# A change to a kernel

A Trainium2 kernel in raw Bass. Each change is traced through the code before it is run; then its result is given, and at the end why.

## The inputs

From the reference program:

~~~python
D_MODEL = 2048
BATCH = 1
SEQ = 256
DEPTH = 1
A_HEADS = 16
A_KV_HEADS = 4
A_HEAD_DIM = 64
A_GROUP = A_HEADS // A_KV_HEADS
WINDOW = 128
A_BLOCK = 128
A_Q_WIDTH = A_HEADS * A_HEAD_DIM
A_KV_WIDTH = A_KV_HEADS * A_HEAD_DIM
N_BUCKETS = 32
MAX_DISTANCE = 128
B_HEADS = 4
B_KEY_DIM = 128
B_VAL_DIM = 256
B_QK_WIDTH = B_HEADS * B_KEY_DIM
B_V_WIDTH = B_HEADS * B_VAL_DIM
B_GATE_RANK = 16
B_GATE_TAU = 16.0
B_CHUNK = 64
D_FF = -(-(8 * D_MODEL) // (3 * 256)) * 256
EPS = 1e-6
NEG_INF = -1e30
IN_SPLITS = (A_Q_WIDTH, A_KV_WIDTH, A_KV_WIDTH,
             B_QK_WIDTH, B_QK_WIDTH, B_V_WIDTH, B_GATE_RANK, B_V_WIDTH,
             D_MODEL, D_MODEL)
IN_WIDTH = sum(IN_SPLITS)
CHUNK = 64
Q_BLOCK = 128
ROPE_THETA = 500000.0
N_MEM = 256
MLA_HEADS = 8
MLA_NOPE = 128
MLA_ROPE = 64
MLA_V = 128
MLA_Q_LORA = 512
MLA_KV_LORA = 256
DSA_HEADS = 8
DSA_HEAD_DIM = 128
DSA_ROT = DSA_HEAD_DIM // 4
IDX_HEADS = 16
IDX_DIM = 64
IDX_ROT = IDX_DIM // 4
TOPK_MAX = 256
X_HEADS = 4
def setup_inputs(seed=0):
    out = dict(first_inputs(seed))
    for name, value in second_inputs(seed + 1).items():
        if name != "x":
            out[name + "_2"] = value
    return out
def setup_inputs(seed=0):
    import zlib
    import numpy as np
    out = dict(_drawn_inputs(seed))
    spreads = {}
    factors = {'sinks': 4.952,
     'gla_norm_g': 3.458,
     'g_cq_2': 8.0,
     'g_ckv_2': 8.0,
     'g_cross_2': 8.0,
     'g_mem_2': 8.0,
     'g_mlp_2': 9.563,
     'g_final_2': 7.934}
    for name, (base, spread) in spreads.items():
        noise = np.random.default_rng([zlib.crc32(name.encode()), seed]).standard_normal(out[name].shape)
        drawn = base * np.exp(spread * noise) if base else spread * noise
        out[name] = __import__('jax').numpy.asarray(drawn.astype(out[name].dtype))
    for name, factor in factors.items():
        out[name] = (out[name] * factor).astype(out[name].dtype)
    return out
~~~

## The kernel

This version passes the check below. Parts that the changes do not touch are left out, as marked.

~~~python
from contextlib import ExitStack
import numpy as np
import concourse.bass as bass
from concourse import mybir
F32 = mybir.dt.float32
F32R = mybir.dt.float32r
I32 = mybir.dt.int32
ALU = mybir.AluOpType
ACT = mybir.ActivationFunctionType
X = mybir.AxisListType.X
P = 128
SEQ, D = 256, 2048
NT = SEQ // P
DC = D // P
EPS = 1e-6
NEG = -1e30
RING = 4
LEAD = RING - 1
CK = 2
COLS = 512
A_HEADS, A_KV, A_DIM = 16, 4, 64
G_HEADS, G_KEY, G_VAL, G_RANK, CHUNK = 4, 128, 256, 16, 64
M_HEADS, M_NOPE, M_ROPE, M_VAL = 8, 128, 64, 128
S_HEADS, S_DIM, S_ROT = 8, 128, 32
I_HEADS, I_DIM, I_ROT = 16, 64, 16
TOPK = 64
TWO_PI = 2 * np.pi
TWO_PI_PARTS = (6.28125, float(np.float16(TWO_PI - 6.28125)), float(TWO_PI - 6.28125 - float(np.float16(TWO_PI - 6.28125))))
PI_BELOW = float(np.nextafter(np.float32(np.pi), np.float32(0)))
ROUND = 1.5 * 2.0 ** 23
C_HEADS, C_DIM = 4, 128
D_FF1, D_FF2 = 5632, 8192
IN1_GLOW = 3 * COLS + 4 * COLS
IN1_OBG = IN1_GLOW + G_RANK
IN1_GA = IN1_OBG + G_HEADS * G_VAL
IN1_GB = IN1_GA + D
IN2_CQ, IN2_CKV, IN2_QD = 0, 512, 832
IN2_QI = IN2_QD + 3 * S_HEADS * S_DIM
IN2_KI = IN2_QI + I_HEADS * I_DIM
C_IDENT, C_TRI, C_REST, C_CAUSAL, C_ZERO, C_CMASK, C_IND, C_FREQ, C_HOT = 0, 128, 256, 384, 512, 640, 768, 770, 802
C_BIASW = 384
C_END = C_HOT + C_BIASW
def constants():
    c = np.zeros((P, C_END), np.float32)
    s, t = np.arange(P)[:, None], np.arange(P)[None, :]
    same = s // CHUNK == t // CHUNK
    c[:, C_IDENT:C_IDENT + P] = s == t
    c[:, C_TRI:C_TRI + P] = (same & (s <= t)) / 16.0
    c[:, C_REST:C_REST + P] = (same & (s > t)) / 16.0
    c[:, C_CAUSAL:C_CAUSAL + P] = same & (s <= t)
    c[:, C_CMASK:C_CMASK + P] = np.where(t // CHUNK <= s // CHUNK, 0.0, NEG)
    c[:, C_IND:C_IND + 2] = (s // CHUNK == np.arange(2)[None]) / 16.0
    half = M_ROPE // 2
    c[:, C_FREQ:C_FREQ + half] = (500000.0 ** (-np.arange(half) / half)).astype(np.float32)
    dist = 255 - np.arange(C_BIASW)
    d = np.maximum(dist, 0)
    large = 16 + (np.log(np.maximum(d, 1).astype(np.float32) / 16) / np.float32(np.log(8.0)) * 16).astype(np.int32)
    bucket = np.where(d < 16, d, np.minimum(large, 31))
    seen = (dist >= 0) & (dist < 128)
    for m in range(C_BIASW):
        if seen[m]:
            c[bucket[m], C_HOT + m] = 1.0
        else:
            c[32, C_HOT + m] = NEG
    return c
TRANSPOSES = {
}
def xp(name, src, col, width, n, dst, idx, mode):
    TRANSPOSES[name] = (src, col, width, n, dst, idx, mode)
for j in range(4):
    xp(f"mem{j}", "mem", 512 * j, 128, 4, "memT", 4 * j, "gain")
    xp(f"u{j}", "u", 512 * j, 128, 4, "xT", 4 * j, "split")
    xp(f"aq{j}", "qkva", 256 * j, 64, 4, "aqT", 4 * j, "act" if j % 2 else "dve")
    xp(f"merged{j}", "merged", 512 * j, 128, 4, "xT", 4 * j, "split")
xp("ak", "qkva", 1024, 64, 4, "akT", 0, "act")
for j in range(2):
    xp(f"ya{j}", "qkva", 512 * j, 128, 4, "yT", 4 * j, "split")
    xp(f"yb{j}", "gla", 512 * j, 128, 4, "yT", 8 + 4 * j, "split")
xp("glow", "glow", 0, 16, 1, "glowT", 0, "dve")
# ... lines 80 to 97 left out
for name, src, i0 in (("hid0", "hb0", 0), ("glu6", "hb0", 20), ("glu5", "hb0", 16), ("relu6", "hb1", 20),
                      ("relu4", "hb1", 12)):
    xp(name, src, 0, 128, 4, "hT", i0, "split")
xp("co", "cqo", 0, 128, 4, "coT", 0, "split")
def attention_groups():
    groups = []
    for kind, heads in (("A", A_HEADS), ("M", M_HEADS), ("S", S_HEADS), ("C", C_HEADS)):
        for t in range(NT):
            for h in range(0, heads, 2):
                groups.append((kind, t, h, SEQ if t or kind == "C" else P))
    return groups
GROUPS = attention_groups()
GROUP0 = {k: [g[0] for g in GROUPS].index(k) for k in "AMSC"}
NGROUPS = {k: sum(g[0] == k for g in GROUPS) for k in "AMSC"}
def attention_slots(kind):
    a, n = GROUP0[kind], NGROUPS[kind]
    slots = []
    for j in range(n + 2):
        slot = [("scores", a + j)] if j < n else []
        if 0 <= j - 1 < n:
            slot.append(("probs_T", a + j - 1))
        if 0 <= j - 2 < n:
            slot.append(("output", a + j - 2))
        slots.append(slot)
    return slots
NORM_OF = {"w_k_cross_2": 0, "w_v_cross_2": 0, "w_in": 1, "w_ffn_gate": 2, "w_ffn_up": 2, "w_in_2": 4, "w_q_cross_2": 5,
           "w_up_2": 6}
def make_block(w, k0, kc, c0, n, lhs, l0, evac, arg=0, needs=()):
    return dict(w=w, k0=k0, kc=kc, c0=c0, n=n, lhs=lhs, l0=l0, evac=evac, arg=arg, needs=needs, norm=NORM_OF.get(w))
def tiles_in(b):
    return -(-b["kc"] // CK)
def block_steps(*args, **kw):
    b = make_block(*args, **kw)
    return [("tile", b, k) for k in range(tiles_in(b))] + [("evac", b, (0, 1))]
def both(name):
    return [("T", name, t) for t in range(NT)]
def weave(dense, slots, every):
    out, slots, n = [], list(slots), 0
    for s in dense:
        out.append(s)
        if s[0] == "tile":
            n += 1
            if n % every == 0 and slots:
                out += slots.pop(0)
    for s in slots:
        out += s
    return out
def pieces_of_norm(n, j, ts=(0, 1)):
    return [s for t in ts for s in (("ssq", n, j, t), ("gained", n, j, t))]
def after_tiles(steps, placed):
    return [x for s in steps for x in [s] + (placed.get(s[2], []) if s[0] == "tile" else [])]
def into_norm(n, blocks, turns):
    out = []
    for j, b in enumerate(blocks):
        if b is None:
            continue
        steps = [("tile", b, k) for k in range(tiles_in(b))] + [("evac", b, (0, 1))]
        out += after_tiles(steps, {k: both(f"u{i}") for (jj, k), i in turns.items() if jj == j}) + pieces_of_norm(n, j)
    return out
def out_of_norm(n, first, whole=None):
    tiles = [("tile", first, k) for k in range(whole or tiles_in(first))]
    return after_tiles(tiles, {0: [("rstd", n, 0), ("rstd", n, 1)], 2: both("u3")}) + (
        [] if whole else [("evac", first, (0, 1))])
U_NEEDS = ("u0", "u1", "u2", "u3")
def schedule():
    S = []
    mem_k = make_block("w_k_cross_2", 0, DC, 0, 512, "memT", 0, "ckv", 0, ("mem0", "mem1", "mem2", "mem3"))
    S += [("gain_T",)]
    for t in range(NT):
        T = [("T", f"mem{j}", t) for j in range(4)]
# ... lines 168 to 280 left out
def hidden_needs(name, n):
    return (None,) * (n - 1) + (name,)
UNIT_STEPS = ("T", "probs_T", "bias_row", "gate_z", "gate_sum", "gate_rest", "gate_decay", "state", "gla_att",
# ... lines 284 to 289 left out
        kind = s[0]
        at = dict(c, nth=seen.get(kind, 0))
        seen[kind] = at["nth"] + 1
        if kind in ("tile", "part"):
# ... lines 294 to 324 left out
        elif kind in ("rstd", "c_norm", "gla_norm"):
# ... lines 326 to 330 left out
        elif kind in UNIT_STEPS:
# ... lines 332 to 343 left out
        elif kind in ("swiglu_up", "relu2_up"):
# ... lines 345 to 363 left out
def build(nc, t_in, out):
    SCHEDULE, TILES, LAST_UNIT, SHAPES = schedule()
    ctx = ExitStack()
    with ctx:
        def sem(name):
            return ctx.enter_context(nc.semaphore(name))
        base = (nc.sbuf_base + 63) // 64 * 64
        top = [base]
        def put(name, shape, dt=F32, at=None):
            size = 4 * int(np.prod(shape[1:]))
            off = top[0] if at is None else at
            if at is None:
                top[0] += (size + 63) // 64 * 64
            assert off + size <= nc.sbuf_usable_end, (name, off + size - nc.sbuf_usable_end)
            return nc.alloc_sbuf_tensor_at(name, shape, dt, offset=off)
# ... lines 379 to 388 left out
        ARENA = top[0]
        K = 1024
        def arena(name, shape, at, dt=F32):
            return put(name, shape, dt, at=ARENA + int(at * K))
# ... lines 393 to 400 left out
        SH = 52
# ... lines 402 to 405 left out
        bias = arena("bias", [P, A_HEADS, SEQ], SH)
# ... lines 407 to 428 left out
        brow = arena("brow", [A_HEADS, C_BIASW], SH + 46)
# ... lines 430 to 456 left out
        SM = 92
# ... lines 458 to 461 left out
        pos_i = arena("pos_i", [P, NT], 104.25, I32)
        ang = arena("ang", [P, 4, NT, 32], 100)
        ckv = arena("ckv", [P, 2, NT, 512], 0)
        ckT = arena("ckT", [P, C_HEADS, SEQ], 8)
        cqo = arena("cqo", [P, NT, 512], 12)
        cqT = arena("cqT", [P, C_HEADS, SEQ], 16)
        coT = (arena("coT_hi", [P, 4, SEQ], 20, F32R), arena("coT_lo", [P, 4, SEQ], 24, F32R))
        acc = [[ctx.enter_context(nc.psum_tensor(f"acc{p}{t}", [P, 512], F32)) for t in range(NT)] for p in range(2)]
        bank = [ctx.enter_context(nc.psum_tensor(f"unit{i}", [P, 512], F32)) for i in range(2)]
        psS = ctx.enter_context(nc.psum_tensor("psS", [P, 2, 256], F32))
        psO = ctx.enter_context(nc.psum_tensor("psO", [P, 2, 256], F32))
        keep_kv = nc.dram_tensor("keep_kv", [2, SEQ, 512], F32, kind="Internal")
        keep_bias = nc.dram_tensor("keep_bias", [A_HEADS, P, C_BIASW], F32, kind="Internal")
        w_landed = [sem(f"w_landed{i}") for i in range(RING)]
        hi_split = sem("hi_split")
        lo_split = sem("lo_split")
        tile_done = sem("tile_done")
        acc0_done = sem("acc0_done")
        acc_free = [[sem(f"acc{p}{t}_free") for t in range(NT)] for p in range(2)]
        unit_done = sem("unit_done")
        unit_hi = sem("unit_hi")
        unit_free = [sem(f"unit{i}_free") for i in range(2)]
        sc_done = sem("scores_done")
        sc_read = sem("scores_read")
        max_done = sem("max_done")
        exp_done = sem("exp_done")
        out_acc = sem("attention_out_acc")
        out_done = sem("attention_out_done")
        ident_in, const_in = sem("ident_in"), sem("const_in")
        mem0_in = [sem(f"mem0_in{j}") for j in range(4)]
        mem1_in = sem("mem1_in")
        gain_mem_in = sem("gain_mem_in")
        x_in = [sem("x_in"), sem("x_again_in")]
        gain_in = [None] + [sem(f"gain_in{i}") for i in range(1, 8)]
        small_in, gcq_in = sem("small_in"), sem("gcq_in")
        ckv_kept, ckv_back = sem("ckv_kept"), sem("ckv_back")
        bias_kept, bias_in = sem("bias_kept"), sem("bias_in")
        out_stored = sem("out_stored")
        gain_turned, gain_T_ready = sem("gain_turned"), sem("gain_T_ready")
        squares = sem("squares")
        gained = sem("gained")
        x_gained = sem("x_gained")
        mean_ready, rstd_ready = sem("mean_ready"), sem("rstd_ready")
        half_known = sem("half_known")
        x_normed = sem("x_normed")
        result_ready = [sem("result01_ready"), sem("result23_ready")]
        z_exp, z_log = sem("z_exp"), sem("z_log")
        la_ready = sem("la_ready")
        decay_exp = sem("decay_exp")
# ... lines 511 to 521 left out
        def acc_ready(eng, b, t, last_tile):
            if t == 0:
                eng.wait_ge(acc0_done, b + 1)
            else:
                eng.wait_ge(tile_done, last_tile + 1)
        def block_read(eng, b, t):
            eng.wait_ge(acc_free[b % 2][t], b // 2 + 1)
        def units_read(eng, n):
            for i in range(2):
                if n >= i:
                    eng.wait_ge(unit_free[i], (n - i) // 2 + 1)
        def over_rms(norm, t):
            if norm is None:
                return 1.0
            c = 13 + 2 * t if norm == 4 else 4 * norm + t
            return stat[:, c:c + 1]
        def norm_known(eng, norm, root):
            if norm is not None:
                eng.wait_ge(rstd_ready, root + 1)
        BLOCK = {}
        for s, at in SCHEDULE:
            if s[0] == "evac":
                BLOCK[s[1]["evac"], s[1]["arg"]] = at["block"]
        BUF = dict(qkva=qkva, gla=gla, glow=glow, idx=idx, c=c_sb, mq=mq, mkv=mkv, dsa=dsa, cqo=cqo)
        SRC = dict(mem=mem_sb, qkva=qkva, gla=gla, glow=glow, merged=sigA, idx=idx, c=c_sb, mout=mout, dsa=dsa, cqo=cqo)
        LHS = dict(memT=memT, xT=xT, yT=yT, cT=cT, coT=coT, hT=hT)
        DST = dict(aqT=aqT, akT=akT, glowT=glowT, gqT=gqT, gkT=gkT, iqT=iqT, ikT=ikT, krT=krT, mqT=mqT, mrT=mrT,
# ... lines 549 to 563 left out
        def heads_view(which, t):
            if which == "idx":
                return idx[:, t, 0:1088].rearrange("p (h d) -> p h d", d=I_DIM), I_ROT // 2
            if which == "kr":
                return c_sb[:, t, 768:832].rearrange("p (h d) -> p h d", d=M_ROPE), M_ROPE // 2
            if which == "mq":
                return mq[:, t, :].rearrange("p (h d) -> p h d", d=M_NOPE + M_ROPE)[:, :, M_NOPE:], M_ROPE // 2
            return dsa[:, t, 0:2048].rearrange("p (h d) -> p h d", d=S_DIM), S_ROT // 2
        def attention(kind):
            if kind == "A":
                return s1, p1, pT1, A_DIM ** -0.5, A_DIM
            scale = {"M": (M_NOPE + M_ROPE) ** -0.5, "S": S_DIM ** -0.5, "C": C_DIM ** -0.5}[kind]
            return s2, p2, pT2, scale, 128
        def values(kind, kt, h):
            if kind == "A":
                return qkva[:, kt, 1280 + (h // 4) * 64:1280 + (h // 4 + 1) * 64]
            if kind == "M":
                return mkv[:, kt, h * 256 + 128:(h + 1) * 256]
            if kind == "S":
                return dsa[:, kt, 2048 + h * 128:2048 + (h + 1) * 128]
            return ckv[:, 1, kt, h * 128:(h + 1) * 128]
        def outputs(kind, t, h, dv):
            to = {"A": qkva, "M": mout, "S": dsa, "C": cqo}[kind]
            return to[:, t, h * dv:(h + 2) * dv].rearrange("p (i v) -> p i v", i=2)
        ident = cst[:, C_IDENT:C_IDENT + P]
        block = ctx.enter_context(nc.Block())
        @block.sync
        def _(sp):
            tok = lambda a: a.rearrange("(t p) d -> p t d", p=P)
            sp.dma_start(cst[:, C_IDENT:C_IDENT + P], t_in["const"][:, C_IDENT:C_IDENT + P]).then_inc(ident_in, 16)
            for j in range(4):
                c = slice(512 * j, 512 * j + 512)
                sp.dma_start(mem_sb[:, 0, c], t_in["mem_2"][0, 0:P, c]).then_inc(mem0_in[j], 16)
            def tile(slot, free, src, kc, n):
                if free is not None:
                    sp.wait_ge(lo_split, free)
                sp.dma_start(w_raw[:, slot, 0:kc, 0:n], src.rearrange("(c p) n -> p c n", p=P)).then_inc(
                    w_landed[slot], 16)
            for s, at in SCHEDULE:
                i = at["tile"]
                if s[0] == "tile" or s[0] == "part" and s[3] == 0:
                    b, k = s[1], s[2]
                    kc = min(CK, b["kc"] - k * CK)
# ... lines 607 to 614 left out
                elif s[0] == "swiglu_up":
                    with sp.Fori(1, s[2]) as r:
                        for j, w in enumerate(("w_ffn_gate", "w_ffn_up")):
                            for k in range(8):
                                tile(k % RING, i - 16 + 8 * j + k - RING + 1 + r * 16,
                                     t_in[w][2 * k * P:(2 * k + 2) * P, bass.ds(r * 512 + s[1] * 512, 512)], 2, 512)
                elif s[0] == "relu2_up":
                    with sp.Fori(1, s[2] // 2) as r:
# ... lines 623 to 643 left out
        def _(pool):
            steps = [0]
            def after(ins):
                steps[0] += 1
                ins.then_inc(pool_step, 1)
                pool.wait_ge(pool_step, steps[0])
            def rows(dst, vec, sm):
                pool.dma_start(dst, vec.unsqueeze(0).broadcast_to([P, vec.shape[0]])).then_inc(sm, 16)
            after(pool.memset(relb[32:33, :], 1.0))
            pool.dma_start(relb[0:32, :], t_in["rel_bias"]).then_inc(small_in, 16)
# ... lines 654 to 657 left out
            for t in range(NT):
                pool.dma_start(pos_i[:, t:t + 1], t_in["positions_2"][0, t * P:(t + 1) * P].unsqueeze(1)).then_inc(small_in, 16)
            roots = [0]
            after(pool.memset(stat[:, 100:108], -0.5))
            def rstd(c0, n):
                roots[0] += 1
                pool.wait_ge(mean_ready, roots[0])
                v = stat[:, c0:c0 + n]
                pool.tensor_tensor(v, v, stat[:, 100:100 + n], ALU.pow).then_inc(rstd_ready, 1)
# ... lines 667 to 679 left out
            for s, at in SCHEDULE:
# ... lines 681 to 683 left out
                elif s[0] == "gain":
# ... lines 685 to 689 left out
                    if n == 5:
                        pool.wait_ge(c_normed, 4)
                        pool.wait_ge(out_done, GROUP0["S"] + NGROUPS["S"])
                        pool.dma_start(ckv[:], keep_kv.ap().rearrange("a (t p) d -> p a t d", p=P)).then_inc(ckv_back, 16)
                    name = ["", "", "norm_ffn_g", "norm_final_g", "g_mix_2", "g_cross_2", "g_mlp_2", "g_final_2"][n]
                    vec = t_in[name]
                    rows((gain4 if n == 4 else gain)[:], vec if len(vec.shape) == 1 else vec[0], gain_in[n])
                elif s[0] == "gained":
# ... lines 698 to 709 left out
                    elif n > 1:
                        block_read(pool, at["block"], t)
                    dst, g = (u_x, gain_x) if n == 1 else (u, gain4 if n == 3 else gain)
                    src = u if n == 3 else x_sb
                    pool.tensor_tensor(dst[:, t, c], src[:, t, c], g[:, c], ALU.mult).then_inc(gained, 1)
                elif s[0] == "rstd":
                    n, t = s[1], s[2]
                    if n == 3:
                        rstd(12 + 2 * t, 2)
                    else:
                        rstd(4 * n + t, 1)
                elif s[0] == "c_norm":
                    rstd(66, 4)
                elif s[0] == "keep_ckv":
                    for i in range(2):
                        for t in range(NT):
                            block_read(pool, BLOCK["ckv", i], t)
                    pool.dma_start(keep_kv.ap().rearrange("a (t p) d -> p a t d", p=P), ckv1[:]).then_inc(ckv_kept, 16)
                elif s[0] == "bias_row":
                    units_read(pool, at["unit"])
                    pool.dma_start(keep_bias[:, :, :], brow[:].unsqueeze(1).broadcast_to([A_HEADS, P, C_BIASW])).then_inc(
                        bias_kept, 16)
                    pool.wait_ge(bias_kept, 16)
                    pool.dma_start(bias[:], bass.AP(tensor=keep_bias, offset=P - 1,
                                                    ap=[[C_BIASW - 1, P], [P * C_BIASW, A_HEADS], [1, SEQ]])).then_inc(bias_in, 16)
                elif s[0] == "gate_log":
                    for t in range(NT):
                        pool.wait_ge(z_log, t + 1)
                        pool.tensor_tensor(la[:, t, :], enb[:, t, :], eb[:, t, :], ALU.subtract).then_inc(la_ready, 1)
                elif s[0] == "gate_sum":
                    t = s[1]
                    pool.wait_ge(decay_exp, t + 1)
                    pool.tensor_tensor(gla[:, t, 0:512], gla[:, t, 0:512], eb[:, t, :], ALU.mult).then_inc(gq_ready, 1)
                elif s[0] == "gate_rest":
                    t = s[1]
                    units_read(pool, at["unit"])
                    after(pool.tensor_tensor(kst[:, t, :], kst[:, t, :], gla[:, t, 512:1024], ALU.mult))
                    pool.tensor_tensor(gla[:, t, 512:1024], gla[:, t, 512:1024], enb[:, t, :], ALU.mult).then_inc(
                        gk_ready, 1)
                elif s[0] == "evac" and s[1]["evac"] in ("sigA", "sigB"):
                    buf, col = (sigA if s[1]["evac"] == "sigA" else sigB), s[1]["arg"]
                    for t in range(NT):
# ... lines 752 to 754 left out
                elif s[0] == "gla_norm":
                    rstd(50, 8)
                    for t in range(NT):
                        pool.wait_ge(ob_normed, t + 1)
                        v = gla[:, t, 0:1024]
                        pool.tensor_tensor(v, v, obg[:, t, :], ALU.mult).then_inc(ob_ready, 1)
                elif s[0] == "evac" and s[1]["evac"] == "merge":
                    j = s[1]["arg"] // 512
                    for t in range(NT):
# ... lines 764 to 787 left out
        def _(act):
            act.dma_start(gain_rows[:], t_in["g_mem_2"][0].rearrange("(c p) -> c p", p=P)).then_inc(gain_mem_in, 16)
            def split_hi(i, slot, uses, free, kc=CK, n=COLS):
                act.wait_ge(w_landed[slot], uses)
                if free is not None:
                    act.wait_ge(tile_done, free)
                act.activation(w_hi[:, slot, 0:kc, 0:n], w_raw[:, slot, 0:kc, 0:n], ACT.Copy).then_inc(hi_split, 1)
            def lead(i, more=0):
                if isinstance(more, int) and i + more >= TILES:
                    return
                static = isinstance(more, int) and more == 0
                split_hi(i, i % RING, 16 * (i // RING + 1) + (0 if static else more * (16 // RING)),
                         (i - RING + 1 if i >= RING else None) if static else i - RING + 1 + more,
                         *(SHAPES.get(i, (CK, COLS)) if static else (CK, COLS)))
            def hi(bk, w, n, dst, i0, t):
                act.activation(dst[0][0:w, i0:i0 + n, t * P:(t + 1) * P],
                               bank[bk][0:w, 0:n * P].rearrange("p (c q) -> p c q", q=P), ACT.Copy).then_inc(unit_hi, 1)
            def hidden_hi(c, t, unit):
                act.wait_ge(unit_done, unit)
                act.activation(hT[0][:, bass.ds(c, 4), t * P:(t + 1) * P],
                               bank[t][:].rearrange("p (c q) -> p c q", q=P), ACT.Copy).then_inc(unit_hi, 1)
            for s, at in SCHEDULE:
                U, B = at["unit"], at["block"]
                if s[0] == "lead" or s[0] == "tile":
                    lead(at["lead"])
                elif s[0] == "scaled" and s[2] < 2:
                    _, n, j, t = s
                    c = slice(512 * j, 512 * j + 512)
                    act.wait_ge(rstd_ready, at["root"] + 1)
                    act.wait_ge(gained, at["gained"] + 1)
                    act.activation(u[:, t, c], u[:, t, c], ACT.Copy, scale=stat[:, 4 * n + t:4 * n + t + 1]).then_inc(
                        result_ready[0], 1)
                elif s[0] == "gain_T":
                    act.wait_ge(gain_turned, 1)
                    act.activation(gain_T[:], psO[:, 0, 0:DC], ACT.Copy).then_inc(gain_T_ready, 1)
                elif s[0] == "ssq":
                    _, n, j, t = s
# ... lines 825 to 833 left out
                        act.wait_ge(squares, at["squares"])
                    act.activation(unwanted[:], src[:, t, c], ACT.Square, accum_out=sums[:, n, t, j:j + 1]).then_inc(squares, 1)
                    if n == 3:
                        act.wait_ge(x_gained, 2 * j + t + 1)
                        act.wait_ge(squares, at["squares"] + 1)
                        act.activation(unwanted[:], u[:, t, c], ACT.Square, accum_out=sums[:, 8, t, j:j + 1]).then_inc(
                            squares, 1)
                elif s[0] == "T":
                    name, t = s[1], s[2]
                    _, _, w, n, dst, i0, mode = TRANSPOSES[name]
                    if mode == "split":
                        act.wait_ge(unit_done, U + 1)
                        hi(U % 2, w, n, LHS[dst], i0, t)
                    elif mode == "gain":
                        act.wait_ge(gain_T_ready, 1)
                        act.wait_ge(unit_done, U + 1)
                        for c in range(i0, i0 + n):
                            ins = act.activation(memT[0][:, c, t * P:(t + 1) * P], bank[U % 2][:, (c - i0) * P:(c - i0 + 1) * P],
                                                 ACT.Copy, scale=gain_T[:, c:c + 1])
                        ins.then_inc(unit_hi, 1)
                    elif mode == "act":
                        if name == "ak" and t == 0:
                            act.wait_ge(ckv_kept, 16)
                        act.wait_ge(unit_done, U + 1)
                        scale = G_KEY ** -0.5 if name == "gq" else 1.0
                        act.activation(DST[dst][0:w, i0:i0 + n, t * P:(t + 1) * P],
                                       bank[U % 2][0:w, 0:n * P].rearrange("p (c q) -> p c q", q=P),
                                       ACT.Copy, scale=scale).then_inc(unit_free[U % 2], 1)
                elif s[0] == "evac":
                    b, what, arg, n = B, s[1]["evac"], s[1]["arg"], s[1]["n"]
                    last = at["tile"] - 1
                    ac = acc[b % 2]
                    if what == "ckv":
                        acc_ready(act, b, 0, last)
                        norm_known(act, 0, 1)
                        act.activation(ckv1[:, arg, 0, :], ac[0][:], ACT.Copy, scale=over_rms(0, 0)).then_inc(
                            acc_free[b % 2][0], 1)
                    elif what in BUF and 0 in s[2]:
                        if what == "gla" and arg == 0:
                            act.wait_ge(gained, 8)
                        acc_ready(act, b, 0, last)
                        norm_known(act, s[1]["norm"], at["root"])
                        act.activation(BUF[what][:, 0, arg:arg + n], ac[0][:, 0:n], ACT.Copy,
                                       scale=over_rms(s[1]["norm"], 0)).then_inc(acc_free[b % 2][0], 1)
                    elif what == "obg":
                        skip = G_RANK if arg == 0 else 0
                        for t in range(NT):
                            acc_ready(act, b, t, last)
                            if skip:
                                act.activation(glow[:, t, :], ac[t][:, 0:skip], ACT.Copy, scale=over_rms(1, t))
                            act.wait_ge(half_known, 1)
                            act.activation(obg[:, t, arg:arg + n - skip], ac[t][:, skip:n], ACT.Tanh,
# ... lines 886 to 912 left out
                elif s[0] == "probs_T":
# ... lines 914 to 917 left out
                    act.activation(attention(kind)[2][:, g % 2, 0:n, :],
                                   bank[U % 2][:, 0:n * P].rearrange("p (c q) -> p c q", q=P), ACT.Copy).then_inc(
                        unit_free[U % 2], 1)
                elif s[0] == "gate_z":
# ... lines 922 to 924 left out
                elif s[0] == "gate_log":
                    for t in range(NT):
                        act.wait_ge(z_exp, t + 1)
                        act.activation(eb[:, t, :], eb[:, t, :], ACT.Ln, bias=1.0).then_inc(z_log, 1)
                elif s[0] == "gate_sum":
                    t = s[1]
                    act.wait_ge(unit_done, U + 1)
                    act.activation(eb[:, t, :], bank[U % 2][:], ACT.Exp).then_inc(decay_exp, 1)
                    act.activation(enb[:, t, :], bank[U % 2][:], ACT.Exp, scale=-1.0).then_inc(unit_free[U % 2], 1)
                elif s[0] == "gate_rest":
                    t = s[1]
# ... lines 936 to 938 left out
                elif s[0] == "gate_decay":
                    act.wait_ge(unit_done, U + 1)
                    act.activation(decay[:], bank[U % 2][:, 0:16], ACT.Exp).then_inc(unit_free[U % 2], 1)
                elif s[0] == "gla_out" and s[2] == 0:
                    act.wait_ge(unit_done, U + 1)
                    act.activation(gla[:, s[1], 0:512], bank[U % 2][:], ACT.Copy).then_inc(unit_free[U % 2], 1)
                elif s[0] == "gla_norm":
                    units_read(act, U - 1)
# ... lines 947 to 970 left out
                elif s[0] in ("swiglu_up", "relu2_up"):
# ... lines 972 to 974 left out
                    with act.Fori(1, s[2] if glu else s[2] // 2) as r:
# ... lines 976 to 978 left out
                        for t in range(NT):
                            if t == 0:
                                act.wait_ge(acc0_done, B + 1 + r * 2)
                            else:
                                act.wait_ge(tile_done, T0 + 8 + m)
                            if glu:
                                act.wait_ge(acc_free[1][t], B // 2 + r)
# ... lines 986 to 992 left out
                        if not glu:
                            for t in range(NT):
                                if t == 0:
                                    act.wait_ge(acc0_done, B + 2 + r * 2)
                                else:
                                    act.wait_ge(tile_done, T0 + 16 + m)
                                act.activation(hb[:, 1, t, :], acc[1][t][:], ACT.Relu,
                                               scale=over_rms(6, t)).then_inc(acc_free[1][t], 1)
# ... lines 1001 to 1008 left out
        def _(pe):
            def products(ac, b_lhs, l0, kc, slot, n, t, start, stop):
                hi_, lo_ = b_lhs
                for c in range(kc):
                    for m, (a, w) in enumerate(((hi_, w_hi), (lo_, w_hi), (hi_, w_lo))):
                        ins = pe.matmul(ac[t][:, 0:n], a[:, l0 + c, t * P:(t + 1) * P], w[:, slot, c, 0:n],
                                        start=start and c == 0 and m == 0, stop=stop and c == kc - 1 and m == 2)
                return ins
            def dense_tile(i, p, free, lhs, l0, kc, n, first, last, more=0, ts=(0, 1)):
                pe.wait_ge(lo_split, i + 1 + more)
                for t in ts:
                    if first and free is not None:
                        pe.wait_ge(acc_free[p][t], free)
                    ins = products(acc[p], lhs, l0, kc, i % RING, n, t, first, last)
                    if t == 0 and last:
                        ins.then_inc(acc0_done, 1)
                if 1 in ts:
                    ins.then_inc(tile_done, 1)
            def bank_free(n):
                if n >= 2:
                    pe.wait_ge(unit_free[n % 2], n // 2)
            def transpose_pieces(bk, pieces, w):
                for i, a in enumerate(pieces):
                    ins = pe.transpose(bank[bk][0:w, i * P:(i + 1) * P], a, ident)
                ins.then_inc(unit_done, 1)
# ... lines 1034 to 1082 left out
            def score_terms(kind, h, t):
                q = slice(t * P, (t + 1) * P)
                if kind == "A":
                    return [(aqT[:, h, q], akT[:, h // 4])]
                if kind == "M":
                    return [(mqT[:, h, q], mkT[:, h]), (mrT[:, h, q], krT[:, 0])]
                if kind == "S":
                    return [(sqT[:, h, q], skT[:, h])]
                return [(cqT[:, h, q], ckT[:, h])]
            LAST_T = {"A": "ak", "M": "mr1", "S": "sk1", "C": "cqq"}
            for s, at in SCHEDULE:
                U, B = at["unit"], at["block"]
# ... lines 1095 to 1219 left out
                    def pieces(j, t):
                        return [hb[:, j, t, c * P:(c + 1) * P] for c in range(4)]
# ... lines 1222 to 1237 left out
                elif s[0] == "down":
                    n, T0 = s[3] // CK, at["tile"]
                    with pe.Fori(0, 2) as r:
                        for j in range(2):
                            for k in range(n):
                                if j == 0 and k in (0, n - 2):
                                    for t in range(NT):
                                        pe.wait_ge(unit_free[t], U // 2 - (k == 0))
# ... lines 1246 to 1248 left out
        def _(dve):
            steps = [0]
            def after(ins):
                steps[0] += 1
                ins.then_inc(dve_step, 1)
                dve.wait_ge(dve_step, steps[0])
            def lead(i, more=0):
                if isinstance(more, int) and i + more >= TILES:
                    return
                dve.wait_ge(hi_split, i + 1 + more)
                slot = i % RING
                kc, n = SHAPES.get(i, (CK, COLS)) if isinstance(more, int) and more == 0 else (CK, COLS)
                dve.tensor_tensor(w_lo[:, slot, 0:kc, 0:n], w_raw[:, slot, 0:kc, 0:n],
                                  w_hi[:, slot, 0:kc, 0:n].bitcast(F32), ALU.subtract).then_inc(
                    lo_split, 1)
            def lo(bk, w, n, dst, i0, t):
                dve.tensor_tensor(dst[1][0:w, i0:i0 + n, t * P:(t + 1) * P],
                                  bank[bk][0:w, 0:n * P].rearrange("p (c q) -> p c q", q=P),
                                  dst[0][0:w, i0:i0 + n, t * P:(t + 1) * P].bitcast(F32), ALU.subtract).then_inc(
                    unit_free[bk], 1)
            def hidden_lo(bk, c, t):
                dve.tensor_tensor(hT[1][:, bass.ds(c, 4), t * P:(t + 1) * P],
                                  bank[bk][:].rearrange("p (c q) -> p c q", q=P),
                                  hT[0][:, bass.ds(c, 4), t * P:(t + 1) * P].bitcast(F32), ALU.subtract).then_inc(
                    unit_free[bk], 1)
            ones = stat[:, 60:64]
            after(dve.memset(ones, 1.0))
            def rstd(root, c0, n, *widths, by=1.0):
                for i, width in enumerate(widths):
                    v = stat[:, c0 + i * n:c0 + (i + 1) * n]
                    ins = dve.tensor_scalar(v, v, by / width, by * EPS, ALU.mult, ALU.add)
                ins.then_inc(mean_ready, 1)
                dve.wait_ge(rstd_ready, root + 1)
            for s, at in SCHEDULE:
                U, B = at["unit"], at["block"]
# ... lines 1284 to 1325 left out
                        dve.wait_ge(gained, at["gained"] + 1)
                        ins = dve.tensor_scalar(u[:, t, c], u[:, t, c], r, None, ALU.mult)
                    else:
                        dve.wait_ge(gain_in[n], 16)
                        ins = dve.scalar_tensor_tensor(out=u[:, t, c], in0=x_sb[:, t, c], scalar=r, in1=gain[:, c],
                                                       op0=ALU.mult, op1=ALU.mult)
                    ins.then_inc(result_ready[1], 1)
                elif s[0] == "T":
                    name, t = s[1], s[2]
                    _, _, w, n, dst, i0, mode = TRANSPOSES[name]
                    if mode == "split":
                        dve.wait_ge(unit_hi, at["split"] + 1)
                        lo(U % 2, w, n, LHS[dst], i0, t)
                    elif mode == "gain":
                        dve.wait_ge(unit_hi, at["split"] + 1)
                        for c in range(i0, i0 + n):
                            q = slice(t * P, (t + 1) * P)
                            ins = dve.scalar_tensor_tensor(out=memT[1][:, c, q], in0=bank[U % 2][:, (c - i0) * P:(c - i0 + 1) * P],
                                                           scalar=gain_T[:, c:c + 1], in1=memT[0][:, c, q].bitcast(F32),
                                                           op0=ALU.mult, op1=ALU.subtract)
                        ins.then_inc(unit_free[U % 2], 1)
                    elif mode == "dve":
                        if name == "glow" and t == 0:
                            after(dve.memset(glowT[0:32], 1.0))
                        dve.wait_ge(unit_done, U + 1)
                        dve.tensor_copy(DST[dst][0:w, i0:i0 + n, t * P:(t + 1) * P],
                                        bank[U % 2][0:w, 0:n * P].rearrange("p (c q) -> p c q", q=P)).then_inc(
                            unit_free[U % 2], 1)
                elif s[0] == "evac":
                    b, what, arg, n = B, s[1]["evac"], s[1]["arg"], s[1]["n"]
                    last = at["tile"] - 1
                    ac = acc[b % 2]
                    if what == "ckv":
                        acc_ready(dve, b, 1, last)
                        norm_known(dve, 0, 1)
                        dve.tensor_scalar(ckv1[:, arg, 1, :], ac[1][:], over_rms(0, 1), None, ALU.mult).then_inc(
                            acc_free[b % 2][1], 1)
                    elif what in BUF and 1 in s[2]:
                        acc_ready(dve, b, 1, last)
                        norm_known(dve, s[1]["norm"], at["root"])
# ... lines 1366 to 1394 left out
                    elif what == "add":
                        if arg == 0 and s[1]["w"] == "w_out":
                            dve.wait_ge(x_in[1], 16)
                        if arg == 0 and s[1]["w"] == "w_out_2" and s[1]["k0"] == 0:
                            dve.wait_ge(x_normed, 8)
                        for t in s[2]:
                            acc_ready(dve, b, t, last)
                            v = x_sb[:, t, arg:arg + 512]
                            dve.tensor_tensor(v, v, ac[t][:], ALU.add).then_inc(acc_free[b % 2][t], 1)
                elif s[0] == "scores":
                    g = s[1]
                    kind, t, h, nk = GROUPS[g]
                    sb_, _, _, scale, _ = attention(kind)
                    if g == GROUP0["A"]:
                        dve.wait_ge(bias_in, 16)
                        dve.wait_ge(ckv_kept, 16)
                    if g >= 2:
                        dve.wait_ge(exp_done, g - 1)
                    dve.wait_ge(sc_done, g + 1)
                    dst, src = sb_[:, g % 2, :, 0:nk], psS[:, :, 0:nk]
                    if kind == "C":
                        ins = dve.tensor_scalar(dst, src, scale, None, ALU.mult)
                    else:
                        if kind == "A":
                            mask = bias[:, h:h + 2, SEQ - nk:SEQ]
                        elif kind == "M":
                            mask = cst[:, C_CMASK + P - nk:C_CMASK + P].unsqueeze(1).broadcast_to([P, 2, nk])
                        else:
                            mask = sel[:, t, 0:nk].unsqueeze(1).broadcast_to([P, 2, nk])
                        ins = dve.scalar_tensor_tensor(out=dst, in0=src, scalar=scale, in1=mask, op0=ALU.mult, op1=ALU.add)
                    ins.then_inc(sc_read, 1)
                    w = nk
                    if kind == "A":
                        after(dve.tensor_copy(sb_[:, g % 2, :, nk:nk + 1], sinks_b[:, h:h + 2].unsqueeze(2)))
                        w = nk + 1
                    dve.wait_ge(sc_read, g + 1)
                    dve.tensor_reduce(stat[:, 40 + 2 * (g % 2):42 + 2 * (g % 2)], sb_[:, g % 2, :, 0:w], X, ALU.max,
                                      negate=True).then_inc(max_done, 1)
                elif s[0] == "output":
# ... lines 1434 to 1441 left out
                    dve.tensor_tensor(outputs(kind, t, h, dv), psO[:, :, 0:dv],
                                      stat[:, 118:120].unsqueeze(2).broadcast_to([P, 2, dv]), ALU.mult).then_inc(out_done, 1)
                elif s[0] == "bias_row":
                    dve.wait_ge(const_in, 16)
                    dve.wait_ge(unit_done, U + 1)
                    dve.tensor_copy(brow[:], bank[U % 2][0:A_HEADS, 0:C_BIASW]).then_inc(unit_free[U % 2], 1)
                elif s[0] == "gate_z":
                    t = s[1]
# ... lines 1450 to 1474 left out
                elif s[0] == "gla_out" and s[2] == 2:
                    dve.wait_ge(unit_done, U + 1)
                    dve.tensor_copy(gla[:, s[1], 512:1024], bank[U % 2][:]).then_inc(unit_free[U % 2], 1)
                elif s[0] == "gla_norm":
                    dve.wait_ge(head_squares, 8)
# ... lines 1480 to 1544 left out
                elif s[0] in ("swiglu_up", "relu2_up"):
                    glu, n = s[0] == "swiglu_up", s[2]
                    T0, B, S0 = at["tile"] - 16, B - 2, at["split"] - (0 if glu else 2)
                    with dve.Fori(1, n if glu else n // 2) as r:
# ... lines 1549 to 1554 left out
                        for t in range(NT):
                            dve.wait_ge(unit_hi, S0 - 2 + t + 1 + r * (2 if glu else 4))
                            hidden_lo(t, (r - 1) * 4 if glu else (r - 1) * 8 + 4, t)
                        for k in range(8):
                            lead(T0 + 8 + k + LEAD, r * 16)
                        for t in range(NT):
                            if glu:
                                if t == 0:
                                    dve.wait_ge(acc0_done, B + 2 + r * 2)
                                else:
                                    dve.wait_ge(tile_done, T0 + 16 + r * 16)
                                dve.wait_ge(acc_free[0][t], B // 2 + 1 + r)
                                dve.scalar_tensor_tensor(out=hb[:, 0, t, :], in0=acc[1][t][:], scalar=over_rms(2, t),
# ... lines 1568 to 1572 left out
                        if not glu:
                            for t in range(NT):
                                dve.wait_ge(unit_hi, S0 + t + 1 + r * 4)
                                hidden_lo(t, r * 8, t)
                elif s[0] == "down":
                    n, T0 = s[3] // CK, at["tile"]
                    with dve.Fori(0, 2) as r:
                        for j in range(2):
                            for k in range(n):
                                lead(T0 + n * j + k + LEAD, r * (2 * n))
                            for t in range(NT):
                                if t == 0:
                                    dve.wait_ge(acc0_done, B + j + 1 + r * 2)
                                else:
                                    dve.wait_ge(tile_done, T0 + n * (j + 1) + r * (2 * n))
                                v = x_sb[:, t, bass.ds(r * 1024 + 512 * j, 512)]
                                dve.tensor_tensor(v, v, acc[j][t][:], ALU.add).then_inc(acc_free[j][t], 1)
def kernel(**inputs):
# ... lines 1591 to 1596 left out
    for name, a in [*inputs.items(), ("const", constants())]:
        a = _np.ascontiguousarray(a)
        arrays[f"in_{name}"] = a
        t_in[name] = nc.dram_tensor(f"in_{name}", a.shape, _mybir.dt.from_np(a.dtype), kind="ExternalInput").ap()
        if name.startswith("w_"):
            t_in[name] = t_in[name][0]
    out = nc.dram_tensor("out_0", (1, SEQ, D), _mybir.dt.float32, kind="ExternalOutput").ap()
# ... lines 1604 to 1607 left out
~~~

## The check

Each version is built for the chip and then run in the instruction-level simulator with its race detector on. The run must end, and the outputs must be finite and agree with the reference within bounds. A version can fail by a data race, a semaphore race, a deadlock, NaN or inf, wrong values, a read of memory that it has not written, or a refusal by the build. The simulator fills memory that was never written with NaN and refuses most reads of bytes that still belong to an earlier tile. The race detector takes semaphore waits and drains, with what follows from them, as order. Queue order serves between TensorE's matmuls and transposes, except in the row-tile case below; on another engine it does not order a compute instruction's write after an earlier compute instruction's read, whatever the distance. It also counts as data races, when nothing orders them, two engines on one PSUM bank and 32-partition quadrant, reads included; two matmuls from different row tiles of one tiling mode into one bank and quadrant; and two Pool instructions in which different Q7 cores both read or both write the same 16 partitions, the cores being counted from each operand's start partition. A wait on an engine's compute instruction covers its earlier compute instructions. Most reads of SBUF or PSUM bytes last written under another tensor's name are refused, padding included.

## Change 1, to the kernel above

~~~diff
--- before.py
+++ after.py
@@ -39,6 +39,8 @@
 IN2_KI = IN2_QI + I_HEADS * I_DIM
 C_IDENT, C_TRI, C_REST, C_CAUSAL, C_ZERO, C_CMASK, C_IND, C_FREQ, C_HOT = 0, 128, 256, 384, 512, 640, 768, 770, 802
 C_BIASW = 384
+BIAS_PIECES = 4
+BIAS_HEADS = 16 // BIAS_PIECES
 C_END = C_HOT + C_BIASW
 def constants():
     c = np.zeros((P, C_END), np.float32)
@@ -471,7 +473,7 @@
         psS = ctx.enter_context(nc.psum_tensor("psS", [P, 2, 256], F32))
         psO = ctx.enter_context(nc.psum_tensor("psO", [P, 2, 256], F32))
         keep_kv = nc.dram_tensor("keep_kv", [2, SEQ, 512], F32, kind="Internal")
-        keep_bias = nc.dram_tensor("keep_bias", [A_HEADS, P, C_BIASW], F32, kind="Internal")
+        keep_bias = nc.dram_tensor("keep_bias", [A_HEADS, C_BIASW], F32, kind="Internal")
         w_landed = [sem(f"w_landed{i}") for i in range(RING)]
         hi_split = sem("hi_split")
         lo_split = sem("lo_split")
@@ -585,6 +587,9 @@
         def outputs(kind, t, h, dv):
             to = {"A": qkva, "M": mout, "S": dsa, "C": cqo}[kind]
             return to[:, t, h * dv:(h + 2) * dv].rearrange("p (i v) -> p i v", i=2)
+        def turned(name, bk, w, n):
+            v = bank[bk][0:w, 0:n * P].rearrange("p (c q) -> p c q", q=P)
+            return v[:, :, ::-1] if name[:2] in ("aq", "ya") else v
         ident = cst[:, C_IDENT:C_IDENT + P]
         block = ctx.enter_context(nc.Block())
         @block.sync
@@ -727,11 +732,14 @@
                     pool.dma_start(keep_kv.ap().rearrange("a (t p) d -> p a t d", p=P), ckv1[:]).then_inc(ckv_kept, 16)
                 elif s[0] == "bias_row":
                     units_read(pool, at["unit"])
-                    pool.dma_start(keep_bias[:, :, :], brow[:].unsqueeze(1).broadcast_to([A_HEADS, P, C_BIASW])).then_inc(
-                        bias_kept, 16)
+                    pool.dma_start(keep_bias[:, :], brow[:]).then_inc(bias_kept, 16)
                     pool.wait_ge(bias_kept, 16)
-                    pool.dma_start(bias[:], bass.AP(tensor=keep_bias, offset=P - 1,
-                                                    ap=[[C_BIASW - 1, P], [P * C_BIASW, A_HEADS], [1, SEQ]])).then_inc(bias_in, 16)
+                    for i in range(BIAS_PIECES):
+                        h = i * BIAS_HEADS
+                        pool.wait_ge(tile_done, at["tile"] + 2 + 4 * i)
+                        pool.dma_start(bias[:, h:h + BIAS_HEADS, :],
+                                       bass.AP(tensor=keep_bias, offset=h * C_BIASW,
+                                               ap=[[1, P], [C_BIASW, BIAS_HEADS], [1, SEQ]])).then_inc(bias_in, 16)
                 elif s[0] == "gate_log":
                     for t in range(NT):
                         pool.wait_ge(z_log, t + 1)
@@ -799,9 +807,8 @@
                 split_hi(i, i % RING, 16 * (i // RING + 1) + (0 if static else more * (16 // RING)),
                          (i - RING + 1 if i >= RING else None) if static else i - RING + 1 + more,
                          *(SHAPES.get(i, (CK, COLS)) if static else (CK, COLS)))
-            def hi(bk, w, n, dst, i0, t):
-                act.activation(dst[0][0:w, i0:i0 + n, t * P:(t + 1) * P],
-                               bank[bk][0:w, 0:n * P].rearrange("p (c q) -> p c q", q=P), ACT.Copy).then_inc(unit_hi, 1)
+            def hi(name, bk, w, n, dst, i0, t):
+                act.activation(dst[0][0:w, i0:i0 + n, t * P:(t + 1) * P], turned(name, bk, w, n), ACT.Copy).then_inc(unit_hi, 1)
             def hidden_hi(c, t, unit):
                 act.wait_ge(unit_done, unit)
                 act.activation(hT[0][:, bass.ds(c, 4), t * P:(t + 1) * P],
@@ -843,7 +850,7 @@
                     _, _, w, n, dst, i0, mode = TRANSPOSES[name]
                     if mode == "split":
                         act.wait_ge(unit_done, U + 1)
-                        hi(U % 2, w, n, LHS[dst], i0, t)
+                        hi(name, U % 2, w, n, LHS[dst], i0, t)
                     elif mode == "gain":
                         act.wait_ge(gain_T_ready, 1)
                         act.wait_ge(unit_done, U + 1)
@@ -856,8 +863,7 @@
                             act.wait_ge(ckv_kept, 16)
                         act.wait_ge(unit_done, U + 1)
                         scale = G_KEY ** -0.5 if name == "gq" else 1.0
-                        act.activation(DST[dst][0:w, i0:i0 + n, t * P:(t + 1) * P],
-                                       bank[U % 2][0:w, 0:n * P].rearrange("p (c q) -> p c q", q=P),
+                        act.activation(DST[dst][0:w, i0:i0 + n, t * P:(t + 1) * P], turned(name, U % 2, w, n),
                                        ACT.Copy, scale=scale).then_inc(unit_free[U % 2], 1)
                 elif s[0] == "evac":
                     b, what, arg, n = B, s[1]["evac"], s[1]["arg"], s[1]["n"]
@@ -1261,9 +1267,8 @@
                 dve.tensor_tensor(w_lo[:, slot, 0:kc, 0:n], w_raw[:, slot, 0:kc, 0:n],
                                   w_hi[:, slot, 0:kc, 0:n].bitcast(F32), ALU.subtract).then_inc(
                     lo_split, 1)
-            def lo(bk, w, n, dst, i0, t):
-                dve.tensor_tensor(dst[1][0:w, i0:i0 + n, t * P:(t + 1) * P],
-                                  bank[bk][0:w, 0:n * P].rearrange("p (c q) -> p c q", q=P),
+            def lo(name, bk, w, n, dst, i0, t):
+                dve.tensor_tensor(dst[1][0:w, i0:i0 + n, t * P:(t + 1) * P], turned(name, bk, w, n),
                                   dst[0][0:w, i0:i0 + n, t * P:(t + 1) * P].bitcast(F32), ALU.subtract).then_inc(
                     unit_free[bk], 1)
             def hidden_lo(bk, c, t):
@@ -1335,7 +1340,7 @@
                     _, _, w, n, dst, i0, mode = TRANSPOSES[name]
                     if mode == "split":
                         dve.wait_ge(unit_hi, at["split"] + 1)
-                        lo(U % 2, w, n, LHS[dst], i0, t)
+                        lo(name, U % 2, w, n, LHS[dst], i0, t)
                     elif mode == "gain":
                         dve.wait_ge(unit_hi, at["split"] + 1)
                         for c in range(i0, i0 + n):
@@ -1348,8 +1353,7 @@
                         if name == "glow" and t == 0:
                             after(dve.memset(glowT[0:32], 1.0))
                         dve.wait_ge(unit_done, U + 1)
-                        dve.tensor_copy(DST[dst][0:w, i0:i0 + n, t * P:(t + 1) * P],
-                                        bank[U % 2][0:w, 0:n * P].rearrange("p (c q) -> p c q", q=P)).then_inc(
+                        dve.tensor_copy(DST[dst][0:w, i0:i0 + n, t * P:(t + 1) * P], turned(name, U % 2, w, n)).then_inc(
                             unit_free[U % 2], 1)
                 elif s[0] == "evac":
                     b, what, arg, n = B, s[1]["evac"], s[1]["arg"], s[1]["n"]
@@ -1405,8 +1409,9 @@
                     g = s[1]
                     kind, t, h, nk = GROUPS[g]
                     sb_, _, _, scale, _ = attention(kind)
+                    if kind == "A" and t == 0 and h % BIAS_HEADS == 0:
+                        dve.wait_ge(bias_in, 16 * (h // BIAS_HEADS + 1))
                     if g == GROUP0["A"]:
-                        dve.wait_ge(bias_in, 16)
                         dve.wait_ge(ckv_kept, 16)
                     if g >= 2:
                         dve.wait_ge(exp_done, g - 1)
~~~

### Trace

1. The diff, hunk by hunk.
- Constants: `BIAS_PIECES = 4`, `BIAS_HEADS = 4`.
- `keep_bias` shrinks from `[A_HEADS, P, C_BIASW]` to `[A_HEADS, C_BIASW]` in DRAM.
- New helper `turned(name, bk, w, n)`: a view of PSUM `bank[bk]`, with the last axis reversed for names starting with "aq" or "ya".
- Pool `bias_row`: one plain store of `brow`, a wait on `bias_kept`, then four loads into `bias[:, h:h+4, :]`. Each load follows a wait on `tile_done`, and each adds 16 to `bias_in`.
- ScalarE `hi` and the "act" transposes read through `turned`.
- VectorE `lo` and the "dve" transposes read through `turned`.
- VectorE `scores`: the wait `bias_in >= 16` becomes 16, 32, 48, 64 at h = 0, 4, 8, 12 of kind A, t = 0.

2. Is the bias content right? The old load read element `P-1 + p*(C_BIASW-1) + h*P*C_BIASW + k`, which is column 127 - p + k of row p in head h. The new one reads `h*C_BIASW + p + k`, which is column p + k. Partition p therefore holds the row for query 127 - p. At p = 0, k = 0 the old column is 127 and the new one 0; at p = 127 they are 0 and 127. The bias is reversed over the queries of a tile. The largest column is 127 + 255 = 382, below 384, so no load leaves its head's row; piece 3 starts at 12*384 = 4608 and ends at 15*384 + 382 = 6142, inside 6144.

3. Are the scores reversed to match? `aqT` is written by aq0..aq3, modes "dve" and "act", both through `turned`. Column j of a tile of `aqT` holds query 127 - j. `score_terms` uses it as the stationary operand with `akT` unreversed, so PSUM partition p is query 127 - p and keys stay in order. For t = 0 the mask slice is `bias[:, h:h+2, 128:256]`, column p + 128 + k. With q = 127 - p the table needs 255 - q + k = 128 + p + k. Equal. For t = 1 the slice starts at 0: column p + k, and q = 255 - p gives 255 - q + k = p + k. Equal.

4. Does the output come back in order? Softmax is per partition, sinks vary only by head, and `values` carry key rows, which stay unturned. `outputs` writes `qkva[:, t, ...]` with rows reversed. The ya0 and ya1 transposes put tokens on the last axis, and `hi` and `lo` both read that axis reversed into `yT`, restoring order. The high and low halves are formed from the same view, so they agree. Among the printed names starting with those letters only aq and ya occur; the transpose names of lines 80 to 97 are left out.

5. Is the reversed read legal? It is a read of PSUM, 4-byte elements, one tensor from PSUM for VectorE, partitions in dim 0 unchanged. The Trainium skill's VectorE page allows a step of -1 for its fast mode, and the operand format has signed steps in use elsewhere. For ScalarE the Trainium skill does not give a case of a step of -1. The destinations keep their positive steps. No rule printed forbids the form; a small doubt about the builder's slice remains.

6. Are the new DRAM accesses ordered? `units_read(pool, at["unit"])` covers the VectorE copy into `brow`, since that copy increments `unit_free`. The store puts 16 on `bias_kept`, and `pool.wait_ge(bias_kept, 16)` precedes all loads. The loads write disjoint heads of `bias`. Nothing is read unwritten: all 16 x 384 words of `keep_bias` come from `brow`, itself written whole by `tensor_copy`. The destination names partitions in dim 0 only. The old waits guarding any former tenant of that arena range are not weakened, because they still stand ahead of the loads on Pool.

7. Can the waits on `tile_done` lock the queues? With T = `at["tile"]`, Pool now stands until T + 2, T + 6, T + 10 and T + 14 tiles are finished. A block of 16 chunks is 8 tiles, so Pool stands across nearly two blocks. A Pool evacuation or gate step placed among those tiles and needed by PE would close a cycle, as would a VectorE wait for piece 0 before its lead for tile T + 1. The placement of `bias_row` in `schedule` is left out (lines 168 to 280), so this stays open without a finding. `tile_done` itself is raised by PE alone, one step per tile, so these waits have one producer.

8. How do the four increments of `bias_in` meet the four waits? VectorE: `dve.wait_ge(bias_in, 16 * (h // BIAS_HEADS + 1))`.
- h = 0 waits for 16, and needs piece 0.
- h = 4 waits for 32, and needs piece 1.
- h = 8 waits for 48.
- h = 12 waits for 64, the full sum.
Pool never waits on `bias_in`. Between the loads it waits only on `tile_done`, which speaks of PE, not of the earlier load.

9. Does that leave two loads in flight on one semaphore? Load 0 is issued after T + 2, load 1 after T + 6. Nothing makes load 0 complete before load 1 starts. Per the Trainium skill's DMA page, a DMA is counted by up to 16 engines that finish independently, and two DMAs in flight sharing a semaphore let the later one's increments fill the earlier one's count. For instance 15 from load 0 and 1 from load 1 give 16, and the wait at h = 0 passes with part of piece 0 missing. The same holds for 32 and 48. Pool issuing both does not help: the page gives no completion order for one queue.

10. Could an indirect chain order them? `tile_done` at T + 6 needs `lo_split` for that tile, issued by VectorE. If VectorE's wait for 16 stood before that lead, load 1 would be issued only after load 0 had been seen. The same would then be needed for 32 before T + 10 and for 48 before T + 14: two score groups for every 4 tiles, starting right after `bias_row`. The first group also needs `ak` and aq transposes and `ckv_kept`. The point of spreading the loads over 14 tiles is to have them in before the scores use them, so the VectorE wait normally stands after later loads are issued. The exact order is in left-out lines. The separate semaphores elsewhere, `mem0_in[j]` for four pieces and `w_landed[slot]` for four slots, show what intermediate waits call for; `bias_in` stays a single one.

11. Is there a missing wait for heads in t = 1? Those groups follow all t = 0 groups, so the wait for 64 at h = 12 covers them. Within t = 0, h = 2 uses heads 2 and 3, covered by piece 0, and h = 6 uses piece 1. The mapping is right; only the partial counts are unsound.

12. Weighing. The arithmetic of the reversal closes on both sides. The strongest fault is in steps 8 and 9: partial waits at 16, 32 and 48 on a semaphore that unordered DMAs raise, met at the first A scores. A lock through Pool's `tile_done` waits is possible but rests on unseen placement. The forecast is a semaphore race on `bias_in`, reported at a VectorE wait before the full sum of 64.

Verdict before the run: it fails with a semaphore race (chance of passing: 27 in 100).

### Result

The version failed with a semaphore race.

~~~text
SemaphoreRace: DVE (I-17697) waits for semaphore $144 bias_in >= 16, which can be met by Pool (I-2386) (incremented it to 16) and also by Pool (I-2392) (incremented it to 64): on hardware the wait may pass after either.
~~~

## Trying a fix

Step 9 found this fault. The `bias_in >= 16` on DVE is the h = 0 wait; Pool's I-2386 is likely the load of piece 0, and I-2392, which brings 64, that of piece 3. Each piece needs its own semaphore, since 32 and 48 are partial sums too.

~~~diff
--- before.py
+++ after.py
@@ -498,5 +498,5 @@
         small_in, gcq_in = sem("small_in"), sem("gcq_in")
         ckv_kept, ckv_back = sem("ckv_kept"), sem("ckv_back")
-        bias_kept, bias_in = sem("bias_kept"), sem("bias_in")
+        bias_kept, bias_in = sem("bias_kept"), [sem(f"bias_in{i}") for i in range(BIAS_PIECES)]
         out_stored = sem("out_stored")
         gain_turned, gain_T_ready = sem("gain_turned"), sem("gain_T_ready")
@@ -740,5 +740,5 @@
                         pool.dma_start(bias[:, h:h + BIAS_HEADS, :],
                                        bass.AP(tensor=keep_bias, offset=h * C_BIASW,
-                                               ap=[[1, P], [C_BIASW, BIAS_HEADS], [1, SEQ]])).then_inc(bias_in, 16)
+                                               ap=[[1, P], [C_BIASW, BIAS_HEADS], [1, SEQ]])).then_inc(bias_in[i], 16)
                 elif s[0] == "gate_log":
                     for t in range(NT):
@@ -1411,5 +1411,5 @@
                     sb_, _, _, scale, _ = attention(kind)
                     if kind == "A" and t == 0 and h % BIAS_HEADS == 0:
-                        dve.wait_ge(bias_in, 16 * (h // BIAS_HEADS + 1))
+                        dve.wait_ge(bias_in[h // BIAS_HEADS], 16)
                     if g == GROUP0["A"]:
                         dve.wait_ge(ckv_kept, 16)
~~~

Each semaphore now has one load and one wait for its full 16, so no other load can fill the count. The waits at h = 0, 4, 8 and 12 together cover all heads before t = 1. Three more semaphores are taken, and a left-out line that names `bias_in` would break on the list. A lock through the `tile_done` waits, or a fault in the reversed reads, may still show. These risks look modest. Chance of passing: 83 in 100.

The patched version passed the check.

The run confirms the cure: each of the four waits now counts its own load to the full 16; the patched version was not run on a chip. No order is added, the loads can still overlap, and no part of the change is given up. The cost is three more semaphores. That I-2386 and I-2392 are the loads of pieces 0 and 3 is a guess, marked "likely". No left-out line broke on the list, and neither of the other feared faults showed.

## Why change 1 failed

The deciding rule is one of order: an increment that a wait does not count is safe when it comes after the wait, or after the increments that the wait counted. The later loads had neither order. The ground is on the Trainium skill's DMA page, as step 9 says. Before the change, one load and one wait for its full 16 protected these lines.

On a chip the failing version could let the first scores read bias words that have not arrived. The page saw stale data of this kind in a test program; for this kernel it is not run, and the spacing of the loads would make it rare.

The trace in hindsight. The forecast was right. Steps 8 and 9 decided it, and they hold. Step 10 rested on left-out lines when it judged that VectorE's wait gives no indirect order; the message settles that for the wait at h = 0 against the DMA that completed the full sum. Step 7 left a possible lock through Pool's `tile_done` waits open. The patched version keeps those waits and ends, so there is no lock. It also keeps the reversed views and the new `keep_bias` addressing, and its outputs agree with the reference, which bears out steps 2 to 5 in the simulator and removes the doubt about the builder's slice.

To carry over. When one DMA is cut into pieces whose consumer waits for each in turn, check whether the pieces share a semaphore. A wait below the full sum is sound only if every piece that it does not count is ordered after the wait, or after the completions of the pieces that it counts. Otherwise give each piece in flight its own semaphore, or wait for the full sum before the first use.
